# Placement of the background modulation-vector steps inside the layer-1 Hyena mixer

A Trainium2 kernel in Tile, reviewed for correctness before it was run.

## The reference

~~~python
import math
import jax, jax.numpy as jnp
from jax import lax
import numpy as np
D_MODEL = 1024
BATCH = 1
SEQ = 512
DEPTH = 2
GRID_W = 64
CTX_LEN = 256
MIX_W = D_MODEL
DA_HEAD_DIM = 64
DA_W = MIX_W // 2
DA_HEADS = DA_W // (2 * DA_HEAD_DIM)
FN_W = MIX_W - DA_W
FN_GROUPS = 4
FN_GW = FN_W // FN_GROUPS
Q_BLOCK = 128
ROPE_THETA = 10000.0
ROPE_AXIS_DIM = DA_HEAD_DIM // 2
HY_FILTER_EMB = 33
HY_FILTER_HIDDEN = 64
HY_DECAY_TARGET = 1e-2
HY_FAST_DECAY = 0.3
HY_SLOW_DECAY = 1.5
FFN_HIDDEN = ((8 * D_MODEL // 3 + 127) // 128) * 128
N_MOD = 6
LN_EPS = 1e-5
F32 = jnp.float32
kernel_name = 'hybrid_diffattn_fnet_hyena_convffn_dit'
def layer_norm(x, g=None, b=None):
    xf = x.astype(F32)
    mu = jnp.mean(xf, -1, keepdims=True)
    var = jnp.mean(jnp.square(xf - mu), -1, keepdims=True)
    y = (xf - mu) * lax.rsqrt(var + LN_EPS)
    if g is not None:
        y = y * g.astype(F32) + b.astype(F32)
    return y.astype(x.dtype)
def ada_params(cvec, w, b):
    m = jax.nn.silu(cvec) @ w + b
    return jnp.split(m[..., None, :], N_MOD, axis=-1)
def modulate(x, shift, scale):
    return layer_norm(x) * (1 + scale) + shift
def dwconv3(u, w, b):
    up = jnp.pad(u, ((0, 0), (1, 1), (0, 0)))
    return up[:, :-2] * w[0] + up[:, 1:-1] * w[1] + up[:, 2:] * w[2] + b
def axial_rope_angles(rows):
    pos_r = jnp.repeat(jnp.arange(rows, dtype=F32), GRID_W)
    pos_c = jnp.tile(jnp.arange(GRID_W, dtype=F32), rows)
    inv = ROPE_THETA ** (-jnp.arange(0, ROPE_AXIS_DIM, 2, dtype=F32) / ROPE_AXIS_DIM)
    return jnp.concatenate([pos_r[:, None] * inv, pos_c[:, None] * inv], -1)
def _rotate(xs, ang):
    x1, x2 = jnp.split(xs, 2, axis=-1)
    cos = jnp.cos(ang)[None, :, None, :].astype(xs.dtype)
    sin = jnp.sin(ang)[None, :, None, :].astype(xs.dtype)
    return jnp.concatenate([x1 * cos - x2 * sin, x2 * cos + x1 * sin], -1)
def rope_2d(x, ang):
    n = ang.shape[-1] // 2
    xr, xc = jnp.split(x, 2, axis=-1)
    return jnp.concatenate([_rotate(xr, ang[:, :n]), _rotate(xc, ang[:, n:])], -1)
def lambda_init(layer_idx):
    return 0.8 - 0.6 * math.exp(-0.3 * layer_idx)
def _split_qk(t):
    B, L, _ = t.shape
    t = t.reshape(B, L, DA_HEADS, 2, DA_HEAD_DIM)
    return t[..., 0, :], t[..., 1, :]
def diff_attention(q1, q2, k1, k2, v, lam):
    B, Lq, H, d = q1.shape
    nb = Lq // Q_BLOCK
    scale = d ** -0.5
    def to_blocks(q):
        return q.reshape(B, nb, Q_BLOCK, H, d).transpose(1, 0, 2, 3, 4)
    def block(qs):
        a1, a2 = qs
        s1 = jnp.einsum('bqhd,bkhd->bhqk', a1, k1).astype(F32) * scale
        s2 = jnp.einsum('bqhd,bkhd->bhqk', a2, k2).astype(F32) * scale
        p = jax.nn.softmax(s1, axis=-1) - lam * jax.nn.softmax(s2, axis=-1)
        return jnp.einsum('bhqk,bkhe->bqhe', p.astype(v.dtype), v)
    o = lax.map(block, (to_blocks(q1), to_blocks(q2)))
    return o.transpose(1, 0, 2, 3, 4).reshape(B, Lq, H, v.shape[-1])
def head_rmsnorm(o, g, post):
    of = o.astype(F32)
    y = of * lax.rsqrt(jnp.mean(of * of, -1, keepdims=True) + LN_EPS) * g.astype(F32) * post
    return y.astype(o.dtype)
def fourier_mix(f):
    B, L, _ = f.shape
    g = f.astype(F32).reshape(B, L, FN_GROUPS, FN_GW)
    return jnp.fft.fftn(g, axes=(1, 3), norm='ortho').real.reshape(B, L, FN_W).astype(f.dtype)
def diff_fourier_mixer(h_lat, h_ctx, w_in, w_out, lq1, lk1, lq2, lk2, subln_g, lam_init, ang, ctx_out):
    B, L, _ = h_lat.shape
    Lc = h_ctx.shape[1]
    lam = (jnp.exp(jnp.sum(lq1.astype(F32) * lk1.astype(F32)))
           - jnp.exp(jnp.sum(lq2.astype(F32) * lk2.astype(F32))) + lam_init)
    post = 1.0 - lam_init
    kv_c = h_ctx @ w_in[:, DA_W:3 * DA_W]
    k1c, k2c = _split_qk(kv_c[..., :DA_W])
    v_c = kv_c[..., DA_W:].reshape(B, Lc, DA_HEADS, 2 * DA_HEAD_DIM)
    p = h_lat @ w_in
    q, k, v, f = jnp.split(p, [DA_W, 2 * DA_W, 3 * DA_W], axis=-1)
    q1, q2 = _split_qk(q)
    k1, k2 = _split_qk(k)
    q1, q2, k1, k2 = rope_2d(q1, ang), rope_2d(q2, ang), rope_2d(k1, ang), rope_2d(k2, ang)
    v = v.reshape(B, L, DA_HEADS, 2 * DA_HEAD_DIM)
    K1 = jnp.concatenate([k1c, k1], axis=1)
    K2 = jnp.concatenate([k2c, k2], axis=1)
    V = jnp.concatenate([v_c, v], axis=1)
    o = head_rmsnorm(diff_attention(q1, q2, K1, K2, V, lam), subln_g, post).reshape(B, L, DA_W)
    y_lat = jnp.concatenate([o, fourier_mix(f)], axis=-1) @ w_out
    y_ctx = None
    if ctx_out:
        q1c, q2c = _split_qk(h_ctx @ w_in[:, :DA_W])
        oc = head_rmsnorm(diff_attention(q1c, q2c, k1c, k2c, v_c, lam), subln_g, post).reshape(B, Lc, DA_W)
        y_ctx = jnp.concatenate([oc, fourier_mix(h_ctx @ w_in[:, 3 * DA_W:])], axis=-1) @ w_out
    return y_lat, y_ctx
def hyena_filter_freq(L, w1, b1, w2, b2, w3, b3, freq, w4):
    t = jnp.linspace(0.0, 1.0, L, dtype=F32)[:, None]
    bands = (HY_FILTER_EMB - 1) // 2
    w = 2.0 * math.pi * jnp.arange(L, dtype=F32)[:, None] / L
    fb = jnp.linspace(1e-4, bands - 1, bands, dtype=F32)[None, :]
    z = jnp.concatenate([t, jnp.cos(fb * w), -jnp.sin(fb * w)], axis=-1)
    fr = freq.astype(F32)
    hdn = jnp.sin(fr * (z @ w1.astype(F32) + b1.astype(F32)))
    hdn = jnp.sin(fr * (hdn @ w2.astype(F32) + b2.astype(F32)))
    hdn = jnp.sin(fr * (hdn @ w3.astype(F32) + b3.astype(F32)))
    h = (hdn @ w4.astype(F32)).reshape(L, 2, D_MODEL)
    min_decay = math.log(HY_DECAY_TARGET) / HY_SLOW_DECAY
    max_decay = math.log(HY_DECAY_TARGET) / HY_FAST_DECAY
    deltas = jnp.abs(jnp.linspace(min_decay, max_decay, D_MODEL, dtype=F32))
    h = h * jnp.exp(-t * deltas)[:, None, :]
    hf, hb = h[:, 0], h[:, 1]
    k2 = jnp.concatenate([hf, jnp.zeros((1, D_MODEL), F32), hb[1:][::-1]], axis=0)
    k2 = k2 / jnp.sum(jnp.abs(k2), axis=0, keepdims=True)
    return jnp.fft.rfft(k2, axis=0)
def hyena_mixer(h, w_in, conv_w, conv_b, filt, d_skip, w_out):
    L = h.shape[1]
    u = dwconv3(h @ w_in, conv_w, conv_b)
    x0, x1, v = jnp.split(u, 3, axis=-1)
    v = v * x1
    k_f = hyena_filter_freq(L, *filt)
    vf = v.astype(F32)
    y = jnp.fft.irfft(jnp.fft.rfft(vf, n=2 * L, axis=1) * k_f[None], n=2 * L, axis=1)[:, :L]
    y = (y + vf * d_skip.astype(F32)).astype(h.dtype)
    return (y * x0) @ w_out
def conv_ffn(h, w_in, conv_w, conv_b, w_out):
    u = dwconv3(h @ w_in, conv_w, conv_b)
    a, g = jnp.split(u, 2, axis=-1)
    return (jax.nn.gelu(a, approximate=False) * g) @ w_out
def setup_inputs(seed: int = 0) -> dict:
    key = jax.random.key(seed)
    ks = jax.random.split(key, 34)
    n_even = (DEPTH + 1) // 2
    n_odd = DEPTH // 2
    beta = (8 * DEPTH) ** -0.25
    D = D_MODEL
    F = FFN_HIDDEN
    H = HY_FILTER_HIDDEN
    def nrm(k, shape, s):
        return jax.random.normal(k, shape, F32) * s
    return {
        'x': nrm(ks[0], (BATCH, SEQ, D), 1.0),
        'c': nrm(ks[1], (BATCH, D), 1.0),
        'ctx': nrm(ks[2], (BATCH, CTX_LEN, D), 1.0),
        'c_ctx': nrm(ks[3], (D,), 1.0),
        'mod_w': nrm(ks[4], (DEPTH, D, N_MOD * D), D ** -0.5),
        'mod_b': nrm(ks[5], (DEPTH, N_MOD * D), 0.02),
        'ln1_g': 1.0 + nrm(ks[6], (DEPTH, D), 0.02),
        'ln1_b': nrm(ks[7], (DEPTH, D), 0.02),
        'ln2_g': 1.0 + nrm(ks[8], (DEPTH, D), 0.02),
        'ln2_b': nrm(ks[9], (DEPTH, D), 0.02),
        'ffn_w_in': nrm(ks[10], (DEPTH, D, 2 * F), D ** -0.5),
        'ffn_conv_w': nrm(ks[11], (DEPTH, 3, 2 * F), 3 ** -0.5),
        'ffn_conv_b': nrm(ks[12], (DEPTH, 2 * F), 0.02),
        'ffn_w_out': nrm(ks[13], (DEPTH, F, D), beta * F ** -0.5),
        'da_w_in': nrm(ks[14], (n_even, D, 3 * DA_W + FN_W), D ** -0.5),
        'da_w_out': nrm(ks[15], (n_even, MIX_W, D), beta * MIX_W ** -0.5),
        'da_lam_q1': nrm(ks[16], (n_even, DA_HEAD_DIM), 0.1),
        'da_lam_k1': nrm(ks[17], (n_even, DA_HEAD_DIM), 0.1),
        'da_lam_q2': nrm(ks[18], (n_even, DA_HEAD_DIM), 0.1),
        'da_lam_k2': nrm(ks[19], (n_even, DA_HEAD_DIM), 0.1),
        'da_subln_g': 1.0 + nrm(ks[20], (n_even, 2 * DA_HEAD_DIM), 0.02),
        'hy_w_in': nrm(ks[21], (n_odd, D, 3 * MIX_W), D ** -0.5),
        'hy_conv_w': nrm(ks[22], (n_odd, 3, 3 * MIX_W), 3 ** -0.5),
        'hy_conv_b': nrm(ks[23], (n_odd, 3 * MIX_W), 0.02),
        'hy_f_w1': nrm(ks[24], (n_odd, HY_FILTER_EMB, H), HY_FILTER_EMB ** -0.5),
        'hy_f_b1': nrm(ks[25], (n_odd, H), 0.1),
        'hy_f_w2': nrm(ks[26], (n_odd, H, H), H ** -0.5),
        'hy_f_b2': nrm(ks[27], (n_odd, H), 0.1),
        'hy_f_w3': nrm(ks[28], (n_odd, H, H), H ** -0.5),
        'hy_f_b3': nrm(ks[29], (n_odd, H), 0.1),
        'hy_f_freq': 1.0 + nrm(ks[30], (n_odd, H), 0.1),
        'hy_f_w4': nrm(ks[31], (n_odd, H, 2 * MIX_W), H ** -0.5),
        'hy_d': nrm(ks[32], (n_odd, MIX_W), 1.0),
        'hy_w_out': nrm(ks[33], (n_odd, MIX_W, D), beta * MIX_W ** -0.5),
    }
def reference(x, c, ctx, c_ctx, mod_w, mod_b, ln1_g, ln1_b, ln2_g, ln2_b,
              ffn_w_in, ffn_conv_w, ffn_conv_b, ffn_w_out,
              da_w_in, da_w_out, da_lam_q1, da_lam_k1, da_lam_q2, da_lam_k2, da_subln_g,
              hy_w_in, hy_conv_w, hy_conv_b, hy_f_w1, hy_f_b1, hy_f_w2, hy_f_b2,
              hy_f_w3, hy_f_b3, hy_f_freq, hy_f_w4, hy_d, hy_w_out):
    n_lat = x.shape[1]
    rows = n_lat // GRID_W
    ang = axial_rope_angles(rows)
    alpha = (2 * DEPTH) ** 0.25
    for i in range(DEPTH):
        even = i % 2 == 0
        ctx_out = any(j % 2 == 0 for j in range(i + 1, DEPTH))
        sh1, sc1, g1, sh2, sc2, g2 = ada_params(c, mod_w[i], mod_b[i])
        h_lat = modulate(x, sh1, sc1)
        if even or ctx_out:
            csh1, csc1, cg1, csh2, csc2, cg2 = ada_params(c_ctx, mod_w[i], mod_b[i])
            h_ctx = modulate(ctx, csh1, csc1)
        if even:
            e = i // 2
            y_lat, y_ctx = diff_fourier_mixer(h_lat, h_ctx, da_w_in[e], da_w_out[e],
                                              da_lam_q1[e], da_lam_k1[e], da_lam_q2[e], da_lam_k2[e],
                                              da_subln_g[e], lambda_init(i), ang, ctx_out)
        else:
            o = i // 2
            filt = (hy_f_w1[o], hy_f_b1[o], hy_f_w2[o], hy_f_b2[o], hy_f_w3[o], hy_f_b3[o],
                    hy_f_freq[o], hy_f_w4[o])
            y_lat = hyena_mixer(h_lat, hy_w_in[o], hy_conv_w[o], hy_conv_b[o], filt, hy_d[o], hy_w_out[o])
            if ctx_out:
                y_ctx = hyena_mixer(h_ctx, hy_w_in[o], hy_conv_w[o], hy_conv_b[o], filt, hy_d[o], hy_w_out[o])
        ffn = (ffn_w_in[i], ffn_conv_w[i], ffn_conv_b[i], ffn_w_out[i])
        x = layer_norm(alpha * x + g1 * y_lat, ln1_g[i], ln1_b[i])
        x = layer_norm(alpha * x + g2 * conv_ffn(modulate(x, sh2, sc2), *ffn), ln2_g[i], ln2_b[i])
        if ctx_out:
            ctx = layer_norm(alpha * ctx + cg1 * y_ctx, ln1_g[i], ln1_b[i])
            ctx = layer_norm(alpha * ctx + cg2 * conv_ffn(modulate(ctx, csh2, csc2), *ffn), ln2_g[i], ln2_b[i])
    return x
_drawn_inputs = setup_inputs
def setup_inputs(seed=0):
    import zlib
    import numpy as np
    out = dict(_drawn_inputs(seed))
    spreads = {}
    factors = {'ffn_conv_b': 6.882,
     'da_lam_q1': 3.562,
     'da_lam_q2': 4.619,
     'da_lam_k2': 3.627,
     'da_subln_g': 28.643,
     'hy_conv_b': 4.877,
     'hy_f_b1': 4.554,
     'hy_f_freq': 7.137}
    for name, (base, spread) in spreads.items():
        noise = np.random.default_rng([zlib.crc32(name.encode()), seed]).standard_normal(out[name].shape)
        drawn = base * np.exp(spread * noise) if base else spread * noise
        out[name] = __import__('jax').numpy.asarray(drawn.astype(out[name].dtype))
    for name, factor in factors.items():
        out[name] = (out[name] * factor).astype(out[name].dtype)
    return out
~~~

## The kernel before

This version deadlocked:

~~~text
DeadlockException: Deadlock detected!
Tile pmf_8050 (needed by I-8051, InstMatmult from kernel.py::251) is waiting for a slot of tag 'big3' of pool 'ps4' (bufs=1); all of that tag's slots are held by py3_7839.
Tile x2_8090 (needed by I-8091, InstDMACopy from kernel.py::1173) is waiting for a slot of tag 'x0' of pool 'X1' (bufs=1); all of that tag's slots are held by x0_7807.
Tile x3_8166 (needed by I-8167, InstDMACopy from kernel.py::1173) is waiting for a slot of tag 'x1' of pool 'X1' (bufs=1); all of that tag's slots are held by x1_7809.
Tile junk10_7968 (needed by I-8045, InstActivation from kernel.py::950) is waiting for a slot of tag 'acc' of pool 'cst' (bufs=1); all of that tag's slots are held by acc13_7292.
Tile wi14_8649 (needed by I-8650, InstDMACopy from kernel.py::170) is waiting for a slot of tag 'raw' of pool 'W' (bufs=3); all of that tag's slots are held by mw150_8645, wi12_8505, wi13_8574.
If the tiles on a line above must be live at the same time, raise bufs= for their tag or give some of them another tag.
  line 1205, in kernel: with tile.TileContext(nc) as tc:
~~~

Parts that the change does not touch are left out, as marked.

~~~python
import math
from contextlib import ExitStack, contextmanager
import numpy as np
import concourse.bass as bass
import concourse.tile as tile
from concourse import mybir
from concourse.masks import make_identity
F32 = mybir.dt.float32
F32R = mybir.dt.float32r
AF = mybir.ActivationFunctionType
ALU = mybir.AluOpType
AX = mybir.AxisListType
PSUM = bass.MemoryType.PSUM
DRAM = bass.MemoryType.DRAM
D = 1024
L = 512
LC = 256
KD = D // 128
FH = 2816
NF = FH // 128
NH = 4
EPS = 1e-5
ALPHA = 4.0**0.25
LAM0 = 0.2
POST = 0.8
TWO_PI = 2.0 * math.pi
MAGIC = 12582912.0
# ... lines 28 to 93 left out
def layouts(I):
    A = {}
# ... lines 96 to 140 left out
class Trunk:
    WB = 4
    NS = 6
    EARLY = 2
    slot = 0
    ATT = "SFLV.SFLVM.VSFLM.SFLVM.SFLVM.SFLVM.SFLVM.SFLVM.SFLVM.LVMS.SFFLVM.SFLVMF.SLVM.SFLVM.SFLVM.SVFLM"
    HY = "GPGSIPSPISPGISGxI"
# ... lines 148 to 152 left out
    def pool(self, name, bufs=1, **kw):
        return self.tc.tile_pool(name=name, bufs=bufs, reuse_waits="tile", **kw)
    def bank(self, tag, bufs, name, n=1):
        shape = [128, 512] if n == 1 else [128, n, 512]
        return self.ps.tile(shape, F32, tag=tag, bufs=bufs, name=name)
# ... lines 158 to 162 left out
    def h_tiles(self, name):
        return tuple(
            Halves([self.H.tile([128, 4, L], F32R, tag=f"h{x}{i}", name=f"{name}{x}{i}") for i in range(2)])
            for x in "hl"
        )
    def raw(self, src, name):
        t = self.W.tile([128, 2048], F32, tag="raw", bufs=3, name=name)
        self.nc.sync.dma_start(t if len(src.shape) == 2 else t.rearrange("p (k d) -> p k d", k=2), src)
        return t
    def constant(self, pool, src, shape, name, **kw):
        ts = []
        for i in range(2):
            t = pool.tile(shape, F32R, name=f"{name}{i}", **kw)
# ... lines 176 to 189 left out
    def wtile(self, tag, shape, name):
# ... lines 191 to 193 left out
        for pool, bufs in self.rings:
            if n < bufs:
                return pool.tile(shape, F32R, tag=tag, bufs=bufs, name=name)
# ... lines 197 to 219 left out
    def tiny(self, tag, n):
        t = self.sm.tile([128, n], F32, tag=tag, bufs=2, name=tag)
# ... lines 222 to 226 left out
    def mod_jobs(self, l, piece):
        nc = self.nc
        acc = self.cst.tile([128, D], F32, tag="acc", name=f"acc{l}{piece}")
# ... lines 230 to 239 left out
        if piece in (2, 5):
            g = self.cst.tile([128, D], F32, tag="gate", name=f"g{l}{piece}")
# ... lines 242 to 262 left out
    def mod_step(self, n=1):
        for _ in range(2 * n):
            next(self.modq, None)
    def mod_after(self, ins):
        self.fence = (ins,)
        with self.behind():
# ... lines 269 to 273 left out
    def mod_tile(self, l, piece, s):
        return self.cst.tile([128, KD], F32, tag=f"mod{piece}{s}", name=f"mod{l}{piece}{s}")
    def ln_rows(self, l, which, scale):
        rows = []
        for i in range(2):
            t = self.rows.tile([128, D], F32, tag=f"row{i}", name=f"ln{l}{which}{i}")
# ... lines 280 to 284 left out
    def run(self):
        nc, tc, I = self.nc, self.tc, self.I
        with ExitStack() as es:
            enter = es.enter_context
            self.cst = enter(tc.tile_pool(name="cst", bufs=1))
            self.sm = enter(tc.tile_pool(name="sm", bufs=1))
            self.W = enter(tc.tile_pool(name="W", bufs=1))
            self.rings, self.turn = [(self.W, self.WB)], {}
            self.H = enter(tc.tile_pool(name="H", bufs=1))
            self.dr = enter(tc.tile_pool(name="dr", bufs=1, space=DRAM))
# ... lines 295 to 297 left out
            ch = hp.pool.tile([128, KD, LC], F32R, name="ch")
            cl = hp.pool.tile([128, KD, LC], F32R, name="cl")
            mp = enter_pool(self.pool("mT"))
            mT = Cols(mp.pool, [4, 5, 6, 7, 0, 1, 2, 3], "mT")
            with tc.tile_pool(name="ps0", bufs=1, space=PSUM) as self.ps:
# ... lines 303 to 312 left out
            xd = [self.dr.tile([4, 128, D], F32, name=f"xd{i}") for i in range(3)]
# ... lines 314 to 358 left out
    def start(self, p):
        nc, I = self.nc, self.I
        c16 = self.sm.tile([16, 128], F32, name="c16")
        nc.scalar.dma_start(c16, I["cc"])
        self.pp = self.cst.tile([128, I["pp"].shape[1]], F32, name="pp")
        xn, mw = {}, {}
        def load_mods(piece, k):
            n = (1 - piece) * 4 + k // 2
            if n < 3:
                w = self.W.tile([128, 2, D], F32, tag="raw", bufs=3, name=f"mw0{piece}{k}")
            else:
                w = p.tile([128, 2, D], F32, tag=f"mw{n}", name=f"mw0{piece}{k}")
# ... lines 371 to 373 left out
        def load_x(i):
            xn[i] = p.tile([128, 2, D], F32, tag=f"xn{i}", name=f"xin{i}")
# ... lines 376 to 381 left out
        self.ident = self.cst.tile([128, 128], F32, name="ident")
        make_identity(nc, self.ident)
        self.ones = self.cst.tile([128, 2], F32, name="ones")
        nc.vector.memset(self.ones, 1.0)
        self.eps = self.cst.tile([128, 2], F32, name="eps")
# ... lines 387 to 391 left out
        self.cT = self.cst.tile([128, KD, 2], F32, name="cT")
# ... lines 393 to 396 left out
        def mods(piece):
            ps = self.bank("pm", 2, f"pm{piece}", 2)
            m2 = self.cst.tile([128, 2, 512], F32, tag=("gate", "acc")[piece], name=f"m2{piece}")[0:2]
# ... lines 400 to 433 left out
        def fill(k):
            sc, sh = (self.mods[0, x, 0][:, k : k + 1] for x in (1, 0))
            f = p.tile([128, L], F32, tag="f1", bufs=2, name=f"f1{k}")
# ... lines 437 to 459 left out
    def plain_norm(self, x, name):
        nc = self.nc
        st = self.sm.tile([128, 2, 8], F32, tag=f"st{name[-1]}", bufs=2, name="st" + name)
# ... lines 463 to 468 left out
    def gate_rows(self):
        nc = self.nc
        acc = self.cst.tile([128, D], F32, tag="acc", name="acc02")
# ... lines 472 to 482 left out
        g = self.cst.tile([128, D], F32, tag="gate", name="g02")
# ... lines 484 to 489 left out
    def context(self, xc, ch, cl):
        for half in range(2):
# ... lines 492 to 497 left out
            for k in range(4):
                kk = 4 * half + k
                sc, sh = (self.mods[0, x, 1][:, kk : kk + 1] for x in (1, 0))
                f = self.p.tile([128, LC], F32, tag="e0", bufs=2, name="fc")
                self.nc.scalar.activation(f, pt[:, k * LC : (k + 1) * LC], AF.Identity, scale=sc, bias=sh)
                self.split(ch[:, kk, :], cl[:, kk, :], f)
    def sine(self, p, ps, i, out):
        nc = self.nc
        ab = p.tile([128, 2, 256], F32, tag="ev", bufs=2, name=f"sa{i}")
# ... lines 507 to 514 left out
    def filter_head(self, p):
        nc, I = self.nc, self.I
        z = p.tile([66, 256], F32, tag="h", bufs=4, name="z")
        nc.scalar.dma_start(z, I["k_z"])
        fw = p.tile([128, 3, 128], F32, tag="h", bufs=4, name="fw")
        nc.scalar.dma_start(fw, I["fw"])
        fb = p.tile([128, 4], F32, name="fb")
# ... lines 522 to 525 left out
        for i in range(3):
            ps = self.bank("po", 1, "pz")[:, 0:256]
            nc.tensor.matmul(ps, fw[0:66, 0] if i == 0 else fw[:, i], cur, start=True, stop=True)
            nx = p.tile([128, 256], F32, tag="h", bufs=4, name=f"hd{i}")
            self.sine(p, ps, i, nx)
            cur = nx
        hi = p.tile([128, 256], F32R, tag="h", bufs=4, name="hdh")
        nc.scalar.copy(hi, cur)
        self.sub(cur, cur, hi)
        self.hst = self.cst.tile([128, 2, 256], F32R, name="hst")
# ... lines 536 to 540 left out
    def filters(self, p, hp):
# ... lines 542 to 547 left out
        self.kd = self.dr.tile([4, 4, 128, 2, 256], F32, name="kd")
        self.rn = self.cst.tile([128, KD, 2], F32, name="rn")
        fw4 = I["fw4"].rearrange("p (b c) -> p b c", b=2)
        yield
        for qt in range(4):
            cs = slice(qt * 256, (qt + 1) * 256)
            dec = p.tile([128, 4, 1, 256], F32, tag="dec", name=f"dec{qt}")
            nc.sync.dma_start(dec, I["k_decay"][qt])
            raw = p.tile([128, 2, 256], F32, tag="h", bufs=3, name=f"w4r{qt}")
            for i in range(2):
                nc.sync.dma_start(raw[i * 64 : (i + 1) * 64], fw4[:, :, cs])
            w4 = p.tile([128, 2, 256], F32, tag="h", bufs=3, name=f"w4{qt}")
            nc.vector.tensor_tensor(w4[:, 0], raw[:, 0], raw[:, 1], op=ALU.add)
            nc.vector.tensor_tensor(w4[:, 1], raw[:, 0], raw[:, 1], op=ALU.subtract)
            w4h, w4l = (p.tile([128, 2, 256], F32R, tag=f"w4{x}", name=f"w4{x}{qt}") for x in "hl")
            self.split(w4h, w4l, w4)
            hh, hl = (p.tile([128, 4, 2, 256], F32R, tag=f"h{x}", name=f"h{x}{qt}") for x in "hl")
            nacc = p.tile([128, 256], F32, tag="nacc", name=f"nacc{qt}")
            for half in range(2):
# ... lines 567 to 572 left out
                for e in range(2):
                    tt = 2 * half + e
                    h = p.tile([128, 2, 256], F32, tag="h", bufs=3, name=f"h{qt}{tt}")
# ... lines 576 to 590 left out
            for s, (q, o) in enumerate(((0, 3), (2, 1))):
                k2 = [p.tile([128, 2, 256], F32, tag=f"k2{i}", name=f"k2{qt}{s}{i}") for i in range(2)]
# ... lines 593 to 602 left out
                for r in range(2):
                    ps = pk[:, r].rearrange("p (e c) -> p e c", e=2)
                    ev = p.tile([128, 256], F32, tag="ev", name="ev")
# ... lines 606 to 623 left out
    def attention(self, th, tl, ch, cl, mT, hp):
        nc, I, p = self.nc, self.I, self.p
        rope = p.tile([128, 2, L], F32, name="rope")
        nc.scalar.dma_start(rope, I["k_rope"])
        lam = p.tile([128, 4, 64], F32, tag="kf", name="lam")
        nc.scalar.dma_start(lam, I["lam"].broadcast_to((128, 256)))
        nc.vector.tensor_tensor(lam[:, 0:2], lam[:, 0:2], lam[:, 2:4], op=ALU.mult)
        ls = self.sm.tile([128, 2], F32, name="ls")
        nc.vector.tensor_reduce(ls, lam[:, 0:2], axis=AX.X, op=ALU.add)
        nc.scalar.activation(ls, ls, AF.Exp)
        nlam = self.sm.tile([128, 1], F32, name="nlam")
        nc.vector.tensor_tensor(nlam, ls[:, 1:2], ls[:, 0:1], op=ALU.subtract)
        nc.vector.tensor_scalar(nlam, nlam, -LAM0, None, op0=ALU.add)
        gp = self.sm.tile([128, 1], F32, name="gp")
# ... lines 638 to 642 left out
        self.ql = [p.tile([128, L], F32R, name=f"ql{s}") for s in range(2)]
# ... lines 644 to 646 left out
        for i, _ in enumerate(self.project_qk(0, *src, between=lambda: self.context(xc, ch, cl))):
            if i == 0:
                for t in range(2):
                    xc.append(p.tile([128, D], F32, tag=f"pt{t}", name=f"xc{t}"))
# ... lines 651 to 655 left out
        def fillers():
# ... lines 657 to 663 left out
            ft = p.tile([128, 2, 2, 128], F32R, tag="rsw", name="fc")
# ... lines 665 to 673 left out
        for b, ops in enumerate(self.ATT.split(".")):
            h, t = divmod(b, 4)
            cur = None
            for op in ops:
                if op == "S":
                    if t == 0:
                        Q, K = self.split_qk(h)
# ... lines 681 to 700 left out
    def roped(self, ps, out, name):
        nc = self.nc
        s = self.p.tile([128, L], F32, tag="rsw", name=name)
# ... lines 704 to 707 left out
    def project_qk(self, h, ch, cl, th, tl, between=None):
# ... lines 709 to 713 left out
        q = p.tile([128, L], F32, tag="qr", name=f"qr{h}")
        self.roped(ps, q, f"q{h}")
        yield
        kf = p.tile([128, LC + L], F32, tag="kf", name=f"kf{h}")
# ... lines 718 to 727 left out
    def project_tokens(self, which, pair, srcs):
# ... lines 729 to 734 left out
        else:
            oh, ol = (p.tile([128, n, 256], F32R, tag=f"v{x}", bufs=2, name=name + x) for x in "hl")
# ... lines 737 to 750 left out
    def split_qk(self, h):
        nc, p = self.nc, self.p
        qr, kf = self.qk[h]
        Q, K = [], []
        for s in range(2):
            a, b = slice(64 * s, 64 * s + 64), slice(64 - 64 * s, 128 - 64 * s)
            qh = p.tile([128, L], F32R, tag=f"qh{s}", name=f"qh{h}{s}")
# ... lines 758 to 761 left out
            ks = p.tile([128, LC + L], F32R, tag=f"ks{s}", name=f"ks{h}{s}")
# ... lines 763 to 766 left out
        self.sums = self.sm.tile([128, 4], F32, tag="sums", bufs=2, name=f"sums{h}")
        return Q, K
    def softmax(self, h, t, Q, K):
        nc, p = self.nc, self.p
        LK = LC + L
# ... lines 772 to 784 left out
        for s in range(2):
            e.append(p.tile([128, LK], F32, tag=f"e{s}", bufs=2 - s, name=f"e{s}"))
# ... lines 787 to 791 left out
    def values(self, h, t, blk, e, sums, mT):
        nc, p = self.nc, self.p
        NK = (LC + L) // 128
        if t % 2 == 0:
            self.pt = [p.tile([128, NK, 256], F32R, tag=f"pt{i}", name=f"pt{h}{t}{i}") for i in range(2)]
# ... lines 797 to 811 left out
        if t == 1:
            self.sq = p.tile([128, L], F32, tag="sq", name=f"sq{h}")
# ... lines 814 to 871 left out
    def out_stage(self, l, which, src, wsrc, order, pre, head, spill=None):
# ... lines 873 to 876 left out
        def prepare(i, shared, spare):
# ... lines 878 to 888 left out
            elif spill:
                sh = self.sp.tile([128, L], F32R, tag="sh", bufs=self.NS, name="sh")
                sl = spill() if i else self.cst.tile([128, L], F32R, tag="acc", name="sl")
# ... lines 892 to 894 left out
            else:
                sh, sl = (self.sp.tile([128, L], F32R, tag=f"s{x}", bufs=3, name=f"s{x}") for x in "hl")
# ... lines 897 to 901 left out
        def rest(xs, th, tl, tail, shared, spare, nxt):
# ... lines 903 to 930 left out
            junk = self.cst.tile([128, 2, 512], F32, tag="acc", name=f"junk{l}{which}")
            for t in range(4):
                for i in range(n - tail, n):
                    accumulate(t, i)
                if t:
                    finish(t - 1)
            finish(3)
        return rest
    def norm_tile(self, l, which, t, py, x, junk, lng, lnb, th, tl):
        nc = self.nc
        final = th is None
        e = self.eps[:, 0:1] if final else self.eps[:, 1:2]
        name = f"{l}{which}{t}"
        y = self.tmp.tile([128, D], F32, tag="tmp0", bufs=2, name="y" + name)
        s1, m1, v1, r1, s2, m2, v2, r2 = self.tiny(f"sv{t % 2}{t // 2}", 8)
        xh, yh = (a.rearrange("p (a b) -> p a b", a=2) for a in (x, y))
        al = 1.0 if l or which else ALPHA
        nc.vector.scalar_tensor_tensor(yh, xh, al, py, op0=ALU.mult, op1=ALU.add, accum_out=s1)
        nc.vector.tensor_scalar(m1, s1, -1.0 / D, None, op0=ALU.mult)
        nc.scalar.activation(junk, yh, AF.Square, bias=m1, accum_out=v1)
        self.rstd(r1, v1, self.eps[:, 0:1], 1.0 / D)
        nc.vector.scalar_tensor_tensor(x, y, m1, lng, op0=ALU.add, op1=ALU.mult)
        nc.vector.scalar_tensor_tensor(
            x, x, r1, lnb, op0=ALU.mult, op1=ALU.add, **({} if final else {"accum_out": s2})
        )
        if final:
            nc.sync.dma_start(self.out[0, t * 128 : (t + 1) * 128], x)
            return
        nl, sc, sh = (l, 4, 3) if which == 0 else (l + 1, 1, 0)
        sc, sh = self.mod(nl, sc), self.mod(nl, sh)
        nc.vector.tensor_scalar(m2, s2, -1.0 / D, None, op0=ALU.mult)
        nc.scalar.activation(y, x, AF.Square, bias=m2, accum_out=v2)
        self.rstd(r2, v2, e, 1.0 / D)
        nc.vector.tensor_tensor(m2, m2, r2, op=ALU.mult)
        nc.scalar.activation(y, x, AF.Identity, scale=r2, bias=m2)
        pt = self.big("pt", 0)
        for k in range(KD):
            nc.tensor.transpose(
                pt[:, k % 2, (k // 2) * 128 : (k // 2 + 1) * 128], y[:, k * 128 : (k + 1) * 128], self.ident
            )
        ts = slice(t * 128, (t + 1) * 128)
        f = self.tmp.tile([128, KD, 128], F32, tag="tmp1", bufs=1 if which == 0 else 2, name="f" + name)
        for k in range(KD):
            ps = pt[:, k % 2, (k // 2) * 128 : (k // 2 + 1) * 128]
            a, b = sc[:, k : k + 1], sh[:, k : k + 1]
            if k % 2:
                nc.vector.tensor_scalar(f[:, k], ps, a, b, op0=ALU.mult, op1=ALU.add)
            else:
                nc.scalar.activation(f[:, k], ps, AF.Identity, scale=a, bias=b)
        for a in (slice(0, 4), slice(4, 8)):
            self.fence = self.split(th[:, a, ts], tl[:, a, ts], f[:, a])
    def mixed(self, l, rest, xs, th, tl):
        with self.pool(f"W3{l}") as pool:
            spare = lambda tag, shape, name, dt=F32R: pool.tile(shape, dt, tag="w3", bufs=10, name=name)
            g = self.ahead([self.I["ffi"][l, j] for j in range(self.EARLY)], f"wi{l}", th, tl)
            rest(xs, th, tl, 6, 5, spare, g)
    def conv(self, ps, col, out):
        nc = self.nc
        w = self.pp[:, col : col + 4]
        nc.scalar.activation(out, ps, AF.Identity, scale=w[:, 1:2], bias=w[:, 3:4])
        nc.vector.scalar_tensor_tensor(out[:, 1:], ps[:, : L - 1], w[:, 0:1], out[:, 1:], op0=ALU.mult, op1=ALU.add)
        return nc.vector.scalar_tensor_tensor(
            out[:, : L - 1], ps[:, 1:], w[:, 2:3], out[:, : L - 1], op0=ALU.mult, op1=ALU.add
        )
    def ffn_in(self, l, hp, th, tl, side):
        nc, I = self.nc, self.I
        hid = []
        self.scratch = lambda shape, name, dt=F32: hp.tile(shape, dt, tag="hid", bufs=NF // 2, name=name)
        next(side, None)
        for j in range(NF):
            if j < self.EARLY:
                ps = self.begun[j]
            else:
                with self.behind(j < self.EARLY + 2):
                    w = self.wsplit(self.raw(I["ffi"][l, j], f"wi{l}{j}"), f"wi{l}{j}")
                ps = self.big("pf")
                for i in range(2):
                    self.proj([(ps[:, i], i, th, tl, slice(0, L))], w)
            for _ in range(2 if j >= self.EARLY else 0):
                next(side, None)
            u = self.tmp.tile([128, 2, L], F32, tag=f"tmp{j % 2}", bufs=2, name="u")
            for i in range(2):
                self.conv(ps[:, i], FCV0 + (l * 2 * NF + i * NF + j) * 4, u[:, i])
            nc.scalar.activation(u[:, 0], u[:, 0], AF.Gelu)
            if j % 2 == 0:
                hid.append(self.scratch([128, 2, L], f"hid{l}{j // 2}"))
            nc.vector.tensor_tensor(hid[j // 2][:, j % 2], u[:, 0], u[:, 1], op=ALU.mult)
            if l or j < 11:
                self.mod_step(1 if j >= 3 or l == 0 else 0)
            else:
                self.mod_step(1 + j % 2)
        for _ in side:
            pass
        self.mod_step(40)
        return hid
    def ffn_out(self, l, hp, hid, xs, nxt, extra=None):
        I = self.I
        n = [0]
        def spare(tag, shape, name, dt=F32R):
            n[0] += 1
            if extra and n[0] <= 2:
                return extra.tile(shape, dt, tag="w4", bufs=2, name=name)
            return hp.tile(shape, dt, tag="hid", bufs=NF // 2, name=name)
        more = 1 if extra else 0
        with self.pool(f"s{l}") as self.sp, self.pool(f"rowsf{l}") as self.rows:
            src = lambda k: hid[k // 2][:, k % 2]
            th, tl, g = None, None, None
            if nxt:
                th, tl = self.h_tiles(nxt)
                g = self.ahead([I["hyxv"][j] for j in range(2)], "wv", th, tl)
            self.out_stage(l, 1, src, I["ffo"][l], range(NF), [], 1)(xs, th, tl, 5 + more, 4 + more, spare, g)
        return th, tl
    def hyena(self, p, th, tl, y, pp):
        nc, I = self.nc, self.I
        fw = self.constant(p, I["k_fwd"], [128, 2048], "fw")
        iv = self.constant(p, I["k_inv"], [128, 8, 256], "iv")
        al = slice(0, L)
        def project(qt):
            v = p.tile([128, 2, L], F32, tag="v", bufs=2, name=f"v{qt}")
            pmh = p.tile([128, 4, 256], F32R, tag="pmh", name=f"pmh{qt}")
            pml = p.tile([128, 4, 256], F32R, tag="pml", name=f"pml{qt}")
            for jj in range(2):
                j = 2 * qt + jj
                if qt:
                    w = self.wsplit(self.raw(I["hyxv"][j], f"wv{j}"), f"wv{j}")
                    ps = [self.bank("px", 4, "px") for _ in range(2)]
                else:
                    ps = [self.begun[j][:, i] for i in range(2)]
                u = p.tile([128, L], F32, tag="u", bufs=2, name="u")
                for i in range(2):
                    if qt:
                        self.proj([(ps[i], i, th, tl, al)], w)
                    ins = self.conv(ps[i], HCV0 + (8 * (i + 1) + j) * 4, v[:, jj] if i else u)
                    if qt:
                        self.mod_after(ins)
                nc.vector.tensor_tensor(v[:, jj], v[:, jj], u, op=ALU.mult)
                f = p.tile([128, 2, 256], F32, tag="f", name="f")
                rev = v[:, jj, 511:255:-1]
                nc.vector.tensor_tensor(f[:, 0], v[:, jj, 0:256], rev, op=ALU.add)
                nc.vector.tensor_tensor(f[:, 1], v[:, jj, 0:256], rev, op=ALU.subtract)
                pt = self.bank("sp", 2, "pt", 2) if qt else self.big("pt")
                for i in range(4):
                    nc.tensor.transpose(
                        pt[:, 0, i * 128 : (i + 1) * 128], f[:, i // 2, (i % 2) * 128 : (i % 2 + 1) * 128], self.ident
                    )
                cs = slice(jj * 128, (jj + 1) * 128)
                self.split(pmh[:, :, cs], pml[:, :, cs], pt[:, 0].rearrange("p (a b) -> p a b", a=4))
            return v, pmh, pml
        def spectra(qt, v, pmh, pml):
            yh = p.tile([128, 8, 256], F32R, tag="yh", name=f"yh{qt}")
            yl = p.tile([128, 8, 256], F32R, tag="yl", name=f"yl{qt}")
            for q in range(4):
                kk = p.tile([128, 2, 256], F32, tag="kk", bufs=2, name="kk")
                nc.sync.dma_start(kk, self.kd[qt, q])
                ps = self.bank("sp", 2, "puw", 2)[:, :, 0:256]
                for uw in range(2):
                    pm = 2 * (uw ^ (q // 2))
                    for kt in range(2):
                        c0 = ((kt * 4 + q) * 2 + uw) * 128
                        self.mm3(
                            ps[:, uw], fw[0][:, c0 : c0 + 128], fw[1][:, c0 : c0 + 128], pmh[:, pm + kt],
                            pml[:, pm + kt], kt == 0, kt == 1,
                        )
                a = p.tile([128, 2, 256], F32, tag="ya", name="ya")
                b = p.tile([128, 2, 256], F32, tag="yb", name="yb")
                nc.vector.tensor_tensor(a, ps, kk[:, 0:1].broadcast_to((128, 2, 256)), op=ALU.mult)
                nc.vector.tensor_tensor(b, ps, kk[:, 1:2].broadcast_to((128, 2, 256)), op=ALU.mult)
                nc.vector.tensor_tensor(a[:, 0], a[:, 0], b[:, 1], op=ALU.add)
                nc.vector.tensor_tensor(a[:, 1], a[:, 1], b[:, 0], op=ALU.subtract)
                self.split(yh[:, 2 * q : 2 * q + 2], yl[:, 2 * q : 2 * q + 2], a)
            return qt, v, yh, yl
        def gates(qt):
            w = self.wsplit(self.raw(I["hyx0"][qt], f"wx{qt}"), f"wx{qt}")
            big = None if qt else self.big("px")
            for i in range(2):
                ps = self.bank("px", 4, "px") if qt else big[:, i]
                self.proj([(ps, i, th, tl, al)], w)
                ins = self.conv(ps, HCV0 + (2 * qt + i) * 4, y[:, 2 * qt + i])
                if qt:
                    self.mod_after(ins)
        def invert(qt, v, yh, yl):
            for jj in range(2):
                j = 2 * qt + jj
                js = slice(jj * 128, (jj + 1) * 128)
                ps = self.bank("sp", 2, "psd", 2)
                for sd in range(2):
                    for q in range(4):
                        yi = 2 * q + ((q // 2) ^ sd)
                        self.mm3(
                            ps[:, sd, 0:256], yh[:, yi, js], yl[:, yi, js], iv[0][:, yi], iv[1][:, yi], q == 0, q == 3
                        )
                o = p.tile([128, L], F32, tag="o", name="o")
                sm = p.tile([128, 256], F32, tag="sm", name="sm")
                nc.scalar.mul(sm, ps[:, 0, 0:256], self.rn[:, j, 0:1])
                dd = ps[:, 1, 0:256]
                nc.vector.scalar_tensor_tensor(o[:, 0:256], dd, self.rn[:, j, 0:1], sm, op0=ALU.mult, op1=ALU.add)
                nc.vector.scalar_tensor_tensor(
                    o[:, 511:255:-1], dd, self.rn[:, j, 1:2], sm, op0=ALU.mult, op1=ALU.add
                )
                self.dump(f"yc{j}", o)
                dj = self.pp[:, HD0 + j : HD0 + j + 1]
                nc.vector.scalar_tensor_tensor(o, v[:, jj], dj, o, op0=ALU.mult, op1=ALU.add)
                self.mod_after(nc.vector.tensor_tensor(y[:, j], o, y[:, j], op=ALU.mult))
        parts, specs, count = {}, {}, dict.fromkeys("GPSI", 0)
        for op in self.HY:
            if op == "x":
                sh, sl = (p.tile([128, 2, L], F32R, tag=f"pm{x}", name=f"pre{x}") for x in "hl")
                pre = [(sh[:, i], sl[:, i]) for i in range(2)]
                rest = self.out_stage(1, 0, lambda k: y[:, k], I["hyo"], range(KD), pre, 2, y.spill)
                continue
            qt = count[op]
            count[op] += 1
            if op == "G":
                gates(qt)
            elif op == "P":
                parts[qt] = project(qt)
                if qt == 0:
                    pp.close()
                    pp = enter_pool(self.pool("ps3", space=PSUM))
                    self.ps = pp.pool
                    self.spare = lambda name: self.bank("sp", 2, name, 2)[:, 0]
            elif op == "S":
                specs[qt] = spectra(qt, *parts[qt])
            else:
                invert(*specs[qt])
        return pp, rest
class Cols:
    def __init__(self, pool, order, name):
        self.pool, self.name = pool, name
        self.tiles = {k: pool.tile([128, L], F32, tag="col", bufs=KD, name=f"{name}{k}") for k in order}
    def spill(self):
        return self.pool.tile([128, L], F32R, tag="col", bufs=KD, name=self.name + "l")
    def __getitem__(self, at):
        p, k, *rest = at
        return self.tiles[k][(p, *rest)]
class Rows:
    def __init__(self, k, pool, src, dst, bufs):
        self.k, self.pool, self.src, self.dst, self.bufs, self.tiles = k, pool, src, dst, bufs, {}
        for t in range(bufs):
            self.load(t)
    def load(self, t):
        self.tiles[t] = self.pool.tile([128, D], F32, tag=f"x{t % self.bufs}", name=f"x{t}")
        self.k.nc.sync.dma_start(self.tiles[t], self.src(t))
    def __getitem__(self, t):
        return self.tiles[t]
    def done(self, t):
        if self.dst is not None:
            self.k.nc.sync.dma_start(self.dst[t], self.tiles[t])
        if t + self.bufs < 4:
            self.load(t + self.bufs)
class Halves:
    def __init__(self, tiles):
        self.tiles = tiles
    def __getitem__(self, at):
        p, k, *rest = at
        if isinstance(k, slice):
            return self.tiles[k.start // 4][(p, slice(None), *rest)]
        return self.tiles[k // 4][(p, k % 4, *rest)]
class enter_pool:
    def __init__(self, cm):
        self.cm = cm
        self.pool = cm.__enter__()
    def close(self):
        self.cm.__exit__(None, None, None)
def kernel(**inputs):
    import concourse.bacc as bacc
    from concourse.bass_utils import run_bass_kernel_spmd
    nc = bacc.Bacc("TRN2", target_bir_lowering=False, num_devices=1)
    arrays, aps = {}, {}
    given = layouts({k: np.asarray(v) for k, v in inputs.items()})
    for name, a in {**given, **shape_constants()}.items():
        arrays["in_" + name] = np.ascontiguousarray(a)
        aps[name] = nc.dram_tensor("in_" + name, a.shape, mybir.dt.from_np(a.dtype), kind="ExternalInput").ap()
    out = nc.dram_tensor("out", (1, L, D), F32, kind="ExternalOutput").ap()
    with tile.TileContext(nc) as tc:
        Trunk(tc, aps, out).run()
    return run_bass_kernel_spmd(nc, [arrays], core_ids=[0]).results[0]["out"]
~~~

## The change

The layer-1 modulation vectors are computed in the background: a queue of small jobs (`modq`) is advanced a little at a time between the heavy pieces of the Hyena mixer. `mod_after` ties each advance to an instruction that has just been issued, so the background work fills gaps without getting ahead of the critical path. This version advances the queue only after the short convolutions of `project` and `gates`. The inverse transform keeps its plain final multiply `y * x0` and no longer drives the queue.

~~~diff
--- before.py
+++ after.py
@@ -1129,9 +1129,9 @@
                 )
                 self.dump(f"yc{j}", o)
                 dj = self.pp[:, HD0 + j : HD0 + j + 1]
                 nc.vector.scalar_tensor_tensor(o, v[:, jj], dj, o, op0=ALU.mult, op1=ALU.add)
-                self.mod_after(nc.vector.tensor_tensor(y[:, j], o, y[:, j], op=ALU.mult))
+                nc.vector.tensor_tensor(y[:, j], o, y[:, j], op=ALU.mult)
         parts, specs, count = {}, {}, dict.fromkeys("GPSI", 0)
         for op in self.HY:
             if op == "x":
                 sh, sl = (p.tile([128, 2, L], F32R, tag=f"pm{x}", name=f"pre{x}") for x in "hl")
~~~

## The check

The check is the build for the chip, then a run in the instruction-level simulator with its race detector on. The run must end, and the outputs must be finite and agree with the reference within bounds. The ways it can end:

A. it passes
B. a data race: two accesses to the same memory (SBUF, PSUM or DRAM) that nothing orders, a PSUM bank conflict among them
C. a semaphore race: a wait that different increments can meet, or an increment or clear that is not ordered with a wait and can change what the wait sees
D. deadlock or hang: instructions wait on each other for ever, whether the build finds the cycle, the simulator stops, or the run times out
E. NaN or inf turns up in an output or on the way
F. wrong values: finite, but they differ from the reference by more than the check allows
G. a read of memory that was never written or still holds another tile's data, or an access out of bounds
H. the build refuses the kernel: no space, an operand or instruction that the hardware rules do not allow, or a check of the builder such as low-precision accumulation
I. the chip stops the program with an error

## The review, before the run

**What the edit does to the data path.** The same `tensor_tensor(y[:, j], o, y[:, j])` is issued with the same operands. Tile still orders it after the gate convolution that wrote `y[:, j]` and before the output stage that reads it. What changes is the pace of `modq` and the last value of `self.fence`.

**Count of queue advances.** `HY = "GPGSIPSPISPGISGxI"` holds four each of G, P, S and I.
- `project` calls `mod_after` only when `qt` is non-zero: 3 × 2 × 2 = 12.
- `gates` does the same: 3 × 2 = 6.
- `invert` used to add 4 × 2 = 8.

The total falls from 26 calls to 18. No other step is added, so the queue is further behind when the mixer returns.

**Where the queue stood before.** In the deadlock message, `junk10` is first written by I-8045, the `AF.Square` into `junk` in `norm_tile`. The tile `pmf_8050` and matmul I-8051 follow almost at once. Between them there is room only for `rstd` and the two `scalar_tensor_tensor` instructions. The matmul therefore comes from `sc, sh = self.mod(nl, sc), self.mod(nl, sh)`, which evidently pulls unfinished jobs on demand. With 26 calls, the closing PSUM step of piece 3 was already too late. With 18 calls at least that step is still pending, and eight calls' worth of earlier work with it.

**Case 1: `acc13` is begun before `rest`.** It holds the only slot of tag `acc`. `junk10` has the same tag and waits for it. `acc13` is freed only after the `pmf` matmuls, which need `big3`, held by `py3`. This is the reported cycle.

**Case 2: a needed accumulator is first created inside `norm_tile` for t=0.** `junk10` now gets the slot. One `junk` serves all four row blocks, so it is freed only after the t=3 Square.
- That Square needs `y` for t=3, of tag `tmp0` with `bufs=2`, so `y` for t=1 must be free.
- `y` for t=1 is free after its transposes into `pt = self.big("pt", 0)`, which need the t=0 `pt` evacuated.
- The t=0 evacuation into `f` uses `sc` and `sh`, hence the accumulator that waits for `junk10`. This is a cycle too.

**PSUM closes a cycle independently of `acc`.** A `big` tile is [128, 2, 512] fp32, two banks. The Trainium skill's "PSUM — Partial Sum Buffer" page gives eight 2 KiB banks per partition, so four such slots fill PSUM. A late `pmf` waits for `py3`, which is released by the t=3 `scalar_tensor_tensor` into `y`. That runs through the same `tmp0` and `pt` chain back to `sh`. Reordering of ready work cannot help, since every link is a slot or data dependence.

The other lines of the message follow from this. `x2` and `x3` wait for rows whose normalisation is stuck. `wi14` is layer 1, j=4, and waits behind raw slots, two of which (`wi12`, `wi13`) drain only when the FFN input exists.

**Checked and found safe.**
- The `x` step does not take `acc` here: `pre` covers i=0 and 1, and later indices use `y.spill`. The report agrees, because `junk10` is the next waiter after `acc13`.
- `gate` is a separate tag, and all 18 remaining calls come before `x`.
- Races and PSUM collisions: Tile's tracking orders the reads and writes of `y`, `o` and `v`. The removed fence carried no data dependence.
- Numerics, shapes, dtypes and initialisation are unchanged.

**Least trusted place.** The on-demand `self.mod(nl, sc)`/`self.mod(nl, sh)` in `norm_tile`, reached while `py0..py3` and `junk10` are live. The queue must be finished before `rest` starts, and this edit moves it the other way. The body of `mod_after` and the code in `run` between the mixer and `mixed` are not shown. A hidden drain there would also have drained the earlier version.

Chances: A 6%, B 1%, C 1%, D 89%, E 0.5%, F 1%, G 0.5%, H 1%, I 0%.

Forecast: D.

## The result

The version deadlocked.

~~~text
DeadlockException: Deadlock detected!
Tile junk10_7960 (needed by I-8037, InstActivation from kernel.py::950) is waiting for a slot of tag 'acc' of pool 'cst' (bufs=1); all of that tag's slots are held by acc13_7446.
Tile x2_8090 (needed by I-8091, InstDMACopy from kernel.py::1173) is waiting for a slot of tag 'x0' of pool 'X1' (bufs=1); all of that tag's slots are held by x0_7799.
Tile x3_8166 (needed by I-8167, InstDMACopy from kernel.py::1173) is waiting for a slot of tag 'x1' of pool 'X1' (bufs=1); all of that tag's slots are held by x1_7801.
Tile pmf_8050 (needed by I-8051, InstMatmult from kernel.py::251) is waiting for a slot of tag 'big3' of pool 'ps4' (bufs=1); all of that tag's slots are held by py3_7831.
Tile wi14_8649 (needed by I-8650, InstDMACopy from kernel.py::170) is waiting for a slot of tag 'raw' of pool 'W' (bufs=3); all of that tag's slots are held by mw150_8645, wi12_8505, wi13_8574.
If the tiles on a line above must be live at the same time, raise bufs= for their tag or give some of them another tag.
  line 1205, in kernel: with tile.TileContext(nc) as tc:
~~~

## The repair

A later version passed the same check. Against the failing version:

~~~diff
--- before.py
+++ after.py
@@ -1124,19 +1124,19 @@
                 nc.scalar.mul(sm, ps[:, 0, 0:256], self.rn[:, j, 0:1])
                 dd = ps[:, 1, 0:256]
                 nc.vector.scalar_tensor_tensor(o[:, 0:256], dd, self.rn[:, j, 0:1], sm, op0=ALU.mult, op1=ALU.add)
                 nc.vector.scalar_tensor_tensor(
                     o[:, 511:255:-1], dd, self.rn[:, j, 1:2], sm, op0=ALU.mult, op1=ALU.add
                 )
                 self.dump(f"yc{j}", o)
                 dj = self.pp[:, HD0 + j : HD0 + j + 1]
                 nc.vector.scalar_tensor_tensor(o, v[:, jj], dj, o, op0=ALU.mult, op1=ALU.add)
-                nc.vector.tensor_tensor(y[:, j], o, y[:, j], op=ALU.mult)
+                self.mod_after(nc.vector.tensor_tensor(y[:, j], o, y[:, j], op=ALU.mult))
         parts, specs, count = {}, {}, dict.fromkeys("GPSI", 0)
         for op in self.HY:
             if op == "x":
                 sh, sl = (p.tile([128, 2, L], F32R, tag=f"pm{x}", name=f"pre{x}") for x in "hl")
                 pre = [(sh[:, i], sl[:, i]) for i in range(2)]
                 rest = self.out_stage(1, 0, lambda k: y[:, k], I["hyo"], range(KD), pre, 2, y.spill)
                 continue
             qt = count[op]
             count[op] += 1
@@ -1147,18 +1147,19 @@
                 if qt == 0:
                     pp.close()
                     pp = enter_pool(self.pool("ps3", space=PSUM))
                     self.ps = pp.pool
                     self.spare = lambda name: self.bank("sp", 2, name, 2)[:, 0]
             elif op == "S":
                 specs[qt] = spectra(qt, *parts[qt])
             else:
                 invert(*specs[qt])
+        self.mod_step(40)
         return pp, rest
 class Cols:
     def __init__(self, pool, order, name):
         self.pool, self.name = pool, name
         self.tiles = {k: pool.tile([128, L], F32, tag="col", bufs=KD, name=f"{name}{k}") for k in order}
     def spill(self):
         return self.pool.tile([128, L], F32R, tag="col", bufs=KD, name=self.name + "l")
     def __getitem__(self, at):
         p, k, *rest = at
~~~

## Which parts matter

Each of these was run through the same check:

- only the part of the repair at lines 1133 to 1133 (from `nc.vector.tensor_tensor(y[:, j], o, y[:, j], op=ALU.mult)`) of the failing version: deadlocked ("DeadlockException: Deadlock detected! / Tile pmf_8050 (needed by I-8051, InstMatmult from kernel.py::251) is waiting for a slot of tag 'big3' of pool 'ps4' (bufs=1); all of that tag's slots are held by py3_7839. / Tile x2_8090 (needed by I-8091, InstDMACopy from kernel.py::1173) is waiting for a slot of tag 'x0' of pool 'X1' (bufs=1); all of that tag's slots are held by x0_7807.")
- only the part of the repair at lines 1156 to 1156 (from `return pp, rest`) of the failing version: passed the check

## Why

**The fault.** The layer-1 modulation jobs are still unfinished when the output stage of the Hyena mixer (`rest`) begins. `norm_tile` calls `sc, sh = self.mod(nl, sc), self.mod(nl, sh)` while the accumulators `py` and the scratch tile `junk` are live. A job's PSUM tile, `pmf_8050`, is then created too late in code order.

**Order of creation, by tile number:** `acc13_7446`, `x0_7799`, `x1_7801`, `py3_7831`, `junk10_7960`, `pmf_8050`, `x2_8090`, `x3_8166`. Each waiter stands after the tile whose slot it wants.

**The cycle:**
1. `junk10` has tag `acc` (`bufs=1`), so it waits until the last user of `acc13` is done. The InstActivation that needs it is `nc.scalar.activation(junk, yh, AF.Square, bias=m1, accum_out=v1)`.
2. `acc13` is still held. The remaining work of its job goes through `pmf_8050`. That job body is left out, so this link is inferred from the message.
3. `pmf_8050` wants `big3`, held by `py3`.
4. `py3` is read by the first `scalar_tensor_tensor` of the t=3 block, which also reads `x3`.
5. `x3` wants tag `x1`, held by `x1` (`t % self.bufs`, two slots).
6. `x1` has later accesses: `x, x, r1, lnb` needs `r1`, which comes from `v1`, which the t=1 Square makes while writing `junk10`. That returns to step 1.

`x2` waits on `x0` in the same way. `wi14` looks like a consequence: two of the raw slots it waits for hold FFN weights (`wi12`, `wi13`) whose input never appears, and the third holds `mw150`, by its name a weight tile of a later job.

**What the edit did.** It lowered the `mod_after` calls in the mixer from 26 to 18. It did not create the cycle, since the earlier version reports the same five waiting tags. The numbers fit a queue left further behind. `x0`, `py3` and `junk10` each come 8 earlier, while `pmf_8050` keeps its number. The gap from the Square to `pmf_8050` grows from 5 (I-8045) to 13 (I-8037). So about eight instruction or tile numbers of job work appear to have moved from before `rest` into the pull inside `norm_tile`.

**The repair.** The runs of parts decide.
- Restoring `self.mod_after(...)` in `invert` alone deadlocks, and the printed lines match the earlier version. By these two runs that line is neither enough for passing nor needed for it.
- `self.mod_step(40)` before `return pp, rest` passes alone. It makes up to 80 `next(self.modq, None)` calls before `rest` is run. The closing step for `acc13` then presumably stands in code order before `py3` and `junk10`, so `junk10` no longer waits for a job that needs the slot of `py3`. At that point `self.ps` is still `ps3` and `self.spare` draws on tag `sp`. The job's PSUM tile therefore probably comes from there instead of `big3`; the allocating line is left out.

This is a cure. It removes the backward dependence by moving the work, and no check is relaxed.

**Not settled.** How many of the 80 steps are needed is not shown, nor whether they empty the queue. Which piece `pmf_8050` belongs to is an inference from `acc13` being the holder. Giving `junk` its own tag was not run. By the listing it would remove step 1, but `pmf_8050` would still stand behind `py3`, whose release also runs through `tmp0`, `pt` and then `sh`.

## On a chip

The build stops with the exception, so no program reaches a chip. The cycle is a real one among slot and data dependences in the code, so waits emitted for it could never be met; the Trainium skill's "Debugging Trainium Hangs" page names unsatisfiable dependencies as a usual cause of hangs.

## The review in hindsight

The review forecast D and had the cause. The deciding step was to place the waiters of the earlier message in code order. It saw that `pmf_8050` follows the Square almost at once and concluded that the matmul comes from the on-demand `self.mod` pull in `norm_tile`. It also counted the calls, 26 to 18, and saw that the edit moves the queue the wrong way. Its sentence "The queue must be finished before `rest` starts" points the way the passing part of the repair goes, though whether the 80 steps finish the queue is not shown.

One point is incomplete. It wrote that "The other lines of the message follow from this. `x2` and `x3` wait for rows whose normalisation is stuck", which is true of the rows but leaves out that the `x1`/`x3` pair is also a link of a cycle. The t=3 `scalar_tensor_tensor` reads `xh`, and `Rows.load` reuses tag `x1` for `x3`. The review closed the way back from `py3` through `tmp0` and `pt` instead. That path also blocks by the listing, so the conclusion stands; the printed message shows the rows.

## What to carry to other kernels

When background jobs share single-slot tags with a later stage, count whether the job queue is finished before that stage creates its tiles. Pacing calls along the way are no guarantee: both 18 and 26 of them deadlocked here, and one bulk advance before the stage passed. When a deadlock report lists several waiters, sort the tiles by number and follow each holder to its last access before calling any line a mere consequence.
